# A change to a kernel

A Trainium2 kernel in Tile for eight cores. Each change is traced through the code before it is run; then its result is given, and at the end why.

## The inputs

From the reference program:

~~~python
D_MODEL = 1024
BATCH = 1
SEQ = 256
DEPTH = 2
N_HEADS = 16
QK_NOPE_DIM = 64
QK_ROPE_DIM = 32
QK_DIM = QK_NOPE_DIM + QK_ROPE_DIM
V_HEAD_DIM = 64
Q_LORA_RANK = 384
KV_LORA_RANK = 256
ROPE_THETA = 10000.0
Q_BLOCK = 128
HYENA_WIDTH = 1024
HYENA_ORDER = 2
SHORT_CONV_WIDTH = 3
FILTER_EMB_DIM = 33
FILTER_HIDDEN = 64
DECAY_TARGET = 1e-2
FAST_DECAY_PCT = 0.3
SLOW_DECAY_PCT = 1.5
N_EXPERTS = 16
EC_CAPACITY_FACTOR = 2
EXPERT_FF = 1408
N_BRANCHES = 2
RMS_EPS = 1e-6
COL_Q = 0
COL_KV = COL_Q + Q_LORA_RANK
COL_KROPE = COL_KV + KV_LORA_RANK
COL_HYENA = COL_KROPE + QK_ROPE_DIM
COL_GATE = COL_HYENA + (HYENA_ORDER + 1) * HYENA_WIDTH
IN_COLS = COL_GATE + N_BRANCHES * D_MODEL
kernel_name = "hybrid_mla_hyena_ec_moe_encoder"
~~~

## The kernel

This version passes the check below. Parts that the changes do not touch are left out, as marked.

~~~python
import math
from contextlib import ExitStack
import ml_dtypes
import numpy as np
import concourse.bass as bass
from concourse import mybir
BF = mybir.dt.bfloat16
F32 = mybir.dt.float32
F16 = mybir.dt.float16
ACT = mybir.ActivationFunctionType
ALU = mybir.AluOpType
AX = mybir.AxisListType
NCORE = 8
ALLC = ("core_a", "core_b", "hbm")
S, D, L = 256, 1024, 2
NLAT = 672
COL_HY, COL_GATE = 672, 3744
FF = 1408
NF = 384
EPS = 1e-6
NR = 8
UNIT = 11264
XS = 1.0 / 16.0
# ... lines 24 to 51 left out
    to = t + S // 2
# ... lines 53 to 71 left out
    tt = pos / S
# ... lines 73 to 80 left out
def kernel(tc, ins, outs):
    nc = tc.nc
    V, A, G, T, SY = nc.vector, nc.scalar, nc.gpsimd, nc.tensor, nc.sync
# ... lines 84 to 95 left out
    with ExitStack() as es:
        cst = es.enter_context(tc.sbuf_pool(name="cst", bufs=1))
        tiny = es.enter_context(tc.sbuf_pool(name="tiny", bufs=1))
        mp = es.enter_context(tc.sbuf_pool(name="mp", bufs=1))
        pools = {k: es.enter_context(tc.psum_pool(name=k, bufs=n)) for k, n in (("ps", 4), ("ph", 3), ("pf", 1))}
        def pst(shape, dt=F32, name="pst", pool="ps"):
            return pools[pool].tile(shape, dt, name=name, tag=pool)
        def at_(off, shape, dt, name):
            return mp.tile(shape, dt, name=name, tag=name, offset=off)
        O_XT, O_B1, O_B3, O_B4, O_B5, O_T = 0, 4096, 8192, 12288, 16384, 20480
        O_HS1, O_TB = 52256, 56352
        O_RING = O_TB + UNIT
        O_AW = O_RING + NR * UNIT
        O_F = O_RING + (NR - 1) * UNIT
        NOSYNC = mybir.DependencyInfo(mybir.DependencyClass.NoSync, mybir.DependencyReason.DATA)
        SYNC = mybir.DependencyInfo(mybir.DependencyClass.Sync, mybir.DependencyReason.DATA)
        feats = cst.tile([33, 256], F32, name="feats")
        G.dma_start(out=feats[:], in_=feats_d[:, :])
        fw1 = cst.tile([33, L, 64], BF, name="fw1")
        G.dma_start(out=fw1[:], in_=ins["filt_w1"].rearrange("l k n -> k l n"))
# ... lines 116 to 126 stand in the diff
        A.dma_start(out=ch[:, 0:144], in_=ch_d[:, 0:144])
        for i, nm in enumerate(("filt_b1", "filt_freq1", "filt_b2", "filt_freq2")):
            A.dma_start(out=fvb[:, i : i + 1], in_=ins[nm].rearrange("l (p u) -> (l p) u", u=1))
        identb = cb[:, 0:128]
        ident = ch[:, 0:128]
        ones = ch[:, 128:144]
        Fz16 = ch[:, 144:912].rearrange("p (n f) -> p n f", n=2)
        Gi16 = ch[:, 912:1936].rearrange("p (k t) -> p k t", k=4)
        cf = cst.tile([128, cf_np.shape[1]], F32, name="cf")
# ... lines 136 to 140 left out
        AWL = (
# ... lines 142 to 145 left out
            ("wgt", [128, 8, 2, 128]),
            ("wab", [128, 8, 128]),
            ("whb", [128, 8, 128]),
            ("wo", [128, 8, 128]),
        )
        aw = [{}, {}]
        def load(after, **kw):
            i = SY.dma_start(**kw)
# ... lines 154 to 160 stand in the diff
                    off = O_AW + 2 * UNIT
                if nm in names:
                    t = at_(off, shape, BF, f"{nm}_{l}")
                    aw[l][nm] = t
                    if nm == "wlat":
                        for h in range(2):
                            load(after, out=t[:, 4 * h : 4 * h + 4], in_=wi[:, 4 * h : 4 * h + 4, 0:NLAT])
                    elif nm in ("why", "wgt"):
                        c0 = COL_HY if nm == "why" else COL_GATE
                        for q in range(shape[2]):
                            load(after, out=t[:, :, q, :], in_=wi[:, :, bass.ds(pid * 128 + (c0 + q * 1024), 128)])
                    elif nm in ("wqb", "wkvb"):
# ... lines 173 to 179 stand in the diff
        slots = [ring + [O_TB] + AW2 + [O_B3], ring[3:8] + [O_TB] + AW2 + ring[0:3] + [O_B3]]
        mw = [[{}, {}], [{}, {}]]
        halved = {}
        def moe_load(l, us, after=None, halves=(0, 1)):
            for u in us:
                e, k = divmod(u, 6)
                off = slots[l][u]
                d = mw[l][e]
                nm = f"mw{l}_{u}"
                if k < 4:
# ... lines 190 to 196 stand in the diff
                        h = 2 * halves[0]
                        load(after, out=t[:, h : h + 2], in_=wv[:, h : h + 2])
                        halved[nm] = t
                    for i in range(4):
                        d[kn, c0 + i] = t[:, i]
                else:
                    h = k - 4
                    t = at_(off, [128, 11, 512], BF, nm)
                    load(after, out=t[:], in_=ins["expert_w_down"][l, e].rearrange("(p c) n -> p c n", c=11)[:, :, h * 512 : h * 512 + 512])
                    d["wd", h] = t
        attn_load(0, [nm for nm, _ in AWL[:5]])
        SY.dma_start(out=cf[:], in_=cf_d[:, :])
        qkn = cst.tile([128, 2, L * 96], BF, name="qkn")
        SY.dma_start(out=qkn[:, 0], in_=ins["q_norm_w"].rearrange("l d -> (l d)").partition_broadcast(128))
        SY.dma_start(out=qkn[:, 1], in_=ins["k_norm_w"].rearrange("l d -> (l d)").partition_broadcast(128))
        scw = cst.tile([128, L * 4, 3], BF, name="scw")
        SY.dma_start(out=scw[:, 0:6], in_=ins["short_conv_w"].rearrange("l j (q c) -> c (l j) q", q=3)[bass.ds(pid * 128, 128)])
# ... lines 214 to 222 stand in the diff
        cl = at_(O_TB, [128, cl_np.shape[1]], F32, "cl")
        Fz32 = cl[:, 0:768].rearrange("p (n f) -> p n f", n=2)
        Gi32 = cl[:, 768:1792].rearrange("p (k t) -> p k t", k=4)
        SY.dma_start(out=cl[:], in_=cl_d[:, :])
        SY.dma_start(out=ch[:, 144:], in_=ch_d[:, 144:])
        attn_load(0, [nm for nm, _ in AWL[5:]])
        fw2 = cst.tile([128, 64], BF, name="fw2")
        G.dma_start(out=fw2[:], in_=ins["filt_w2"].rearrange("l k n -> (l k) n"))
        fw3 = cst.tile([128, 2, 128], BF, name="fw3")
        G.dma_start(out=fw3[:], in_=ins["filt_w3"].rearrange("l k (o c) -> (l k) o c", o=2)[:, :, bass.ds(pid * 128, 128)])
        dec = cst.tile([128, 2, 128], F32, name="dec")
        G.dma_start(out=dec[:], in_=dec_d[bass.ds(pid, 1)].rearrange("o p n c -> (o p) n c"))
        skip = cst.tile([1, L, 2, 128], BF, name="skip")
        G.dma_start(out=skip[:], in_=ins["filt_skip"].rearrange("(u l) o c -> u l o c", u=1))
        FS = at_(O_F, [128, 5632], F16, "FS")
        def fs_(o, shape, dt=F32):
            n = int(np.prod(shape[1:])) * (2 if dt == F32 else 1)
            v = FS[0 : shape[0], o // 2 : o // 2 + n]
            if dt == F32:
                v = v.bitcast(F32)
            if len(shape) == 3:
                v = v.rearrange("p (a b) -> p a b", a=shape[1])
# ... lines 245 to 258 stand in the diff
            for _ in range(n):
# ... lines 260 to 280 stand in the diff
        def rstd_of(parts, o):
            rs_n[0] += 1
            k = o.shape[1]
            v, hv, y = (tn([128, 8], nm)[:, 0:k] for nm in ("rsv", "rsh", "rsy"))
            ti = tn([128, 8], "rsi", I32)[:, 0:k]
            for sl, ssq_ap, n, eps in parts:
                V.tensor_scalar(out=v[:, sl], in0=ssq_ap, scalar1=1.0 / n, scalar2=eps, op0=ALU.mult, op1=ALU.add)
            V.tensor_scalar(out=ti, in0=v.bitcast(I32), scalar1=1, scalar2=None, op0=ALU.logical_shift_right)
            V.tensor_scalar(out=y.bitcast(I32), in0=ti, scalar1=-1.0, scalar2=float(0x5F375A86), op0=ALU.mult, op1=ALU.add)
# ... lines 290 to 295 left out
        def mlp(order):
            w1f, w2f, w3f = fs_(3072, [33, 128]), fs_(3584, [128, 128]), fs_(4096, [128, 256])
            v, kq, h1, h2 = (fs_(5120 + 1024 * i, [128, 256]) for i in range(4))
# ... lines 299 to 305 left out
            V.tensor_copy(out=w3f, in_=fw3[:].rearrange("p o c -> p (o c)"))
            hin, wm, kk = feats[:], w1f, 33
            for i in range(2):
                p = pst([128, 256], name=f"mlp{i}", pool="pf")
                mi = T.matmul(p[:], lhsT=wm[:kk, :], rhs=hin[:kk, :], start=True, stop=True)
                tc.add_manual_dep(mi.ins, order.ins.name, NOSYNC)
                V.tensor_scalar(out=v, in0=p[:], scalar1=fv[:, 2 * i : 2 * i + 1], scalar2=fv[:, 2 * i + 1 : 2 * i + 2], op0=ALU.add, op1=ALU.mult)
                V.tensor_scalar(out=kq, in0=v, scalar1=12582912.0, scalar2=-12582912.0, op0=ALU.add, op1=ALU.add)
                V.tensor_tensor(out=v, in0=v, in1=kq, op=ALU.subtract)
                h = (h1, h2)[i]
# ... lines 316 to 322 stand in the diff
            for n in range(2):
# ... lines 324 to 330 stand in the diff
                op=ALU.mult,
            )
            A.activation(out=ha, in_=hd, func=ACT.Abs)
            pn = pst([128, 512], name=f"hn{l}", pool="pf")
            for n in range(2):
                T.matmul(pn[0:1, 256:512], lhsT=ones[:, 0:1], rhs=ha[:, n], start=(n == 0), stop=(n == 1))
            for o in range(2):
                for n in range(2):
                    T.matmul(pn[:, o : o + 1], lhsT=ha[:, n, o * 128 : o * 128 + 128], rhs=ones[:, 0:1], start=(n == 0), stop=(n == 1))
            rnT = tiny.tile([128, 2], F32, name=f"rnT{l}")
            V.reciprocal(out=rnT[:], in_=pn[:, 0:2])
            V.tensor_tensor(out=rn[0:1], in0=pn[0:1, 256:512], in1=skip[:, l].rearrange("u o c -> u (o c)"), op=ALU.mult)
# ... lines 343 to 355 stand in the diff
        for _ in range(14):
            T.matmul(w0[:], lhsT=zt[:, 0:128], rhs=zt[:], start=True, stop=True)
        xT = at_(O_XT, [128, 8, 256], BF, "xT_in")
        for h in range(2):
# ... lines 360 to 372 stand in the diff
            V.tensor_tensor(out=sq[:, 3:8], in0=xT[:, 3:8], in1=xT[:, 3:8], op=ALU.mult)
            p = pst([128, 2], name=f"ssq{nm}")
            for tt in range(2):
                for c in range(8):
                    T.matmul(p[:, tt : tt + 1], lhsT=sq[:, c, tt * 128 : tt * 128 + 128], rhs=ones[:, 0:1], start=(c == 0), stop=(c == 7))
            s = tiny.tile([128, 2], F32, name=f"s{nm}")
# ... lines 379 to 385 stand in the diff
            hp = l == 0
            DT = F32 if hp else F16
            idt = identf if hp else ident
            xw = at_(O_B1, [128, 8, 256], F16, f"xw{l}")
            for c in range(8):
                if hp or c % 3 == 2:
                    xi = A.activation(out=xw[:, c], in_=xT[:, c], func=ACT.Copy, scale=n1f[:, l, c : c + 1])
                else:
                    xi = V.tensor_scalar(out=xw[:, c], in0=xT[:, c], scalar1=n1f[:, l, c : c + 1], scalar2=None, op0=ALU.mult)
# ... lines 395 to 400 left out
            np_ = len(xws)
            s1 = norm_stats(xT, f"a{l}", EPS if hp else EPS * XS * XS, O_B3)
            if l == 0:
                mlp_out = mlp(xt_i)
            lsl = [pst([128, 256], name=f"lat{l}{m}", pool=("ps", "ph")[m // 3])[:] for m in range(5)]
            lat_is = []
# ... lines 407 to 443 left out
            q_ps = pst([128, 2, 192], name=f"q{l}")
            for tt in range(2):
                for m in range(3):
                    for i, ll in enumerate(lats):
                        T.matmul(q_ps[:, tt], lhsT=ll[:, m, tt * 128 : tt * 128 + 128], rhs=a["wqb"][:, m], start=(m == 0 and i == 0), stop=(m == 2 and i == np_ - 1))
            kv_ps = pst([128, 2, 2, 128], name=f"kv{l}")
            for tt in range(2):
                for m in range(2):
# ... lines 452 to 458 stand in the diff
            sp = pst([128, 256], name=f"s1b{l}", pool="ph")
            for tt in range(2):
                T.transpose(sp[:, tt * 128 : tt * 128 + 128], s1x[:, tt], identf)
            S1B = at_(O_H + 6176, [128, 256], F32, f"S1B{l}")
# ... lines 463 to 469 stand in the diff
                V.tensor_copy(out=scwf[:, 3], in_=scw[:, 6 + l]),
# ... lines 471 to 491 stand in the diff
                for n in range(2):
                    zp = pst([96, 4, 128], name=f"zf{l}{n}", pool="ph")
                    for m in range(4):
                        for tt in range(2):
                            T.matmul(zp[:, m], lhsT=Fz[:, tt, m * 96 : m * 96 + 96], rhs=z[:, tt], start=(tt == 0), stop=(tt == 1))
                    H = flt[l][0][:, :, n * 128 : n * 128 + 128]
                    m1 = at_(O_H + 3104, [96, 4, 128], DT, f"m1{l}{n}")
                    m2 = at_(O_H + 7200, [96, 4, 128], DT, f"m2{l}{n}")
                    V.tensor_tensor(out=m1[:], in0=zp[:], in1=H[:, 0:4], op=ALU.mult)
                    V.tensor_tensor(out=m2[:, 0:2], in0=zp[:, 2:4], in1=H[:, 4:6], op=ALU.mult)
                    V.tensor_tensor(out=m2[:, 2:4], in0=zp[:, 0:2], in1=H[:, 6:8], op=ALU.mult)
                    ys = [m1, m2]
                    if hp:
# ... lines 505 to 510 stand in the diff
                        yq = pst([128, 2, 128], name=f"yj{l}{n}", pool="ph")
                        yps[1] = yq[:, 1]
                    for k, yy in enumerate(ys):
# ... lines 514 to 527 stand in the diff
                vv = at_(O_T + 15872, [128, 2, 2, 64], F16, f"vv{l}")
                qkf = qk[:].rearrange("p n h c -> p (n h) c")
                r8 = tiny.tile([128, 8], F32, name=f"r8{l}")
                for tt in range(2):
                    A.activation(out=qk[:, tt, 0:2].rearrange("p h c -> p (h c)"), in_=q_ps[:, tt], func=ACT.Copy, scale=sA[:, 0, tt : tt + 1])
                    V.tensor_scalar(out=qk[:, tt, 2:4, 0:64], in0=kv_ps[:, tt, :, 0:64], scalar1=sA[:, 1, tt : tt + 1], scalar2=None, op0=ALU.mult)
                    V.tensor_scalar(out=qk[:, tt, 2:4, 64:96], in0=kr_ps[:, tt].unsqueeze(1).broadcast_to([128, 2, 32]), scalar1=s1[:, tt : tt + 1], scalar2=None, op0=ALU.mult)
                for tt in range(2):
                    A.activation(out=qks[:, 4 * tt : 4 * tt + 4], in_=qkf[:, 4 * tt : 4 * tt + 4], func=ACT.Square)
                    V.tensor_reduce(out=r8[:, 4 * tt : 4 * tt + 4], in_=qks[:, 4 * tt : 4 * tt + 4], axis=AX.X, op=ALU.add)
# ... lines 538 to 540 left out
                scale = 96 ** -0.5
                for j in range(2):
                    sl = qk[:, :, 2 * j : 2 * j + 2]
                    wv = qkn[:, j, l * 96 : l * 96 + 96].unsqueeze(1).unsqueeze(1).broadcast_to([128, 2, 2, 96])
# ... lines 545 to 573 left out
                for i, qsrc in enumerate(qkbs):
                    qkT = at_((O_T + 5120, O_T + 10752)[i], [96, 4, 256], F16, f"qkTs{l}{i}")
                    for jj in range(2):
                        qkT_ps = pst([96, 2, 256], F16, name=f"qkT{l}{i}{jj}")
                        for j in range(2):
                            for tt in range(2):
                                ti = T.transpose(qkT_ps[:, j, tt * 128 : tt * 128 + 128], qsrc[:, tt, 2 * jj + j], ident)
                                if i == 0 and jj == 0 and j == 0 and tt == 0:
                                    tc.add_manual_dep(ti.ins, ui.ins.name, NOSYNC)
# ... lines 583 to 588 left out
                atn = at_(O_T + 15360, [128, 2, 128], F16, f"at{l}")
# ... lines 590 to 608 left out
                for h in range(2):
                    pT_ps = pst([128, 2, 256], F16, name=f"pT{l}{h}")
                    for kt in range(2):
                        for tt in range(2):
                            T.transpose(pT_ps[:, kt, tt * 128 : tt * 128 + 128], pes[h][:, tt, kt * 128 : kt * 128 + 128], ident)
                    pT = at_(O_T + 2560 + 1024 * h, [128, 2, 256], F16, f"pTs{l}{h}")
                    V.tensor_copy(out=pT[:], in_=pT_ps[:])
                    o_ps = pst([128, 2, 64], name=f"o{l}{h}")
                    for tt in range(2):
# ... lines 618 to 690 stand in the diff
            for tt in range(2):
                for c in range(8):
                    li = T.matmul(lg_ps[:, tt], lhsT=xT[:, c, tt * 128 : tt * 128 + 128], rhs=rwn[:, l, c], start=(c == 0), stop=(c == 7))
            s2 = norm_stats(xT, f"m{l}", EPS * XS * XS, O_B1)
            lg = tiny.tile([128, 2, 18], F32, name=f"lgs{l}")
            V.tensor_tensor(out=lg[:], in0=lg_ps[:], in1=s2[:].unsqueeze(2).broadcast_to([128, 2, 18]), op=ALU.mult)
            nm = tiny.tile([128, 2], F32, name=f"nm{l}")
            V.tensor_reduce(out=nm[:], in_=lg[:, :, 2:18], axis=AX.X, op=ALU.max, negate=True)
            for tt in range(2):
                ex = A.activation(out=lg[:, tt], in_=lg[:, tt], func=ACT.Exp, bias=nm[:, tt : tt + 1])
# ... lines 701 to 710 left out
            for tt in range(2):
# ... lines 712 to 715 left out
                tc.add_manual_dep(xe.ins, ex.ins.name, NOSYNC)
            wl = warm(14, xi_, "ph")
            ars = [pst([128, 2, 256], name=f"ar{l}{k}", pool=("ps", "pf")[k]) for k in range(2)]
            for e in range(2):
                for ar in ars:
                    for tt in range(2):
                        ai = T.transpose(ar[:, e, tt * 128 : tt * 128 + 128], afb[:, tt * 2 + e], identf)
                        tc.add_manual_dep(ai.ins, wl.ins.name, NOSYNC)
# ... lines 724 to 729 left out
            for e in range(2):
# ... lines 731 to 734 left out
                for tt in range(2):
                    i = e * 2 + tt
                    V.tensor_scalar(out=P4[:, tt, 32 * e : 32 * e + 32], in0=io32[:, 0:32], scalar1=rk[:, 0, i : i + 1], scalar2=rk[:, 1, i : i + 1], op0=ALU.add, op1=ALU.is_equal)
            for e in range(2):
                V.tensor_copy(out=PG[:, :, e].rearrange("p t (q s) -> p t q s", q=4), in_=P4[:, :, 32 * e : 32 * e + 32].unsqueeze(2).broadcast_to([128, 2, 4, 32]))
            xss = []
            for e in range(2):
                xs_ps = pst([128, 8, 32], name=f"xs{l}{e}")
                for c in range(8):
# ... lines 744 to 750 stand in the diff
                for tt in range(2):
                    T.matmul(gt_ps[:, e : e + 1], lhsT=PG[:, tt, e], rhs=afh[:, tt, e : e + 1], start=(tt == 0), stop=(tt == 1))
            gt = tiny.tile([128, 2], F32, name=f"gts{l}")
            V.tensor_scalar(out=gt[:], in0=gt_ps[:], scalar1=0.5 * XS, scalar2=None, op0=ALU.mult)
            pt_ps = pst([64, 256], F16, name=f"pt{l}")
            for tt in range(2):
                T.transpose(pt_ps[:, tt * 128 : tt * 128 + 128], P4[:, tt], ident)
            pt = at_(O_M + 25600, [64, 256], F16, f"pts{l}")
            A.copy(out=pt[:], in_=pt_ps[:])
            PT = at_(O_M + 4096, [64, 8, 256], F16, f"PT{l}")
            with tc.collective(replica_groups=groups, shared_outs=[PT[:]], sems=1) as cc:
                (recv,) = cc.sems
                cc.remote_dma_broadcast_einops(PT[:], pt[:], remote_sem=recv, repeat="R p t -> S p R t")
                cc.wait_inc(recv, 16, acquire=[PT[:]])
            osb = at_(O_M + 12288, [64, 8, 128], F16, f"osb{l}")
            hts = []
            for e in range(2):
                m = mw[l][e]
                pl = ("ph", "ps")[e]
# ... lines 770 to 786 left out
            for e in range(2):
# ... lines 788 to 792 left out
                for q in range(4):
                    src = ops[q // 2][32 * q : 32 * q + 32, :].rearrange("p (s c) -> p s c", s=2)
                    sc_ap = gt[32 * q : 32 * q + 32, e : e + 1]
                    if q < 2:
                        ov = V.tensor_scalar(out=osb[32 * e : 32 * e + 32, 2 * q : 2 * q + 2, :], in0=src, scalar1=sc_ap, scalar2=None, op0=ALU.mult)
                    else:
                        A.activation(out=osb[32 * e : 32 * e + 32, 2 * q : 2 * q + 2, :], in_=src, func=ACT.Copy, scale=sc_ap)
            oR = at_(O_M + 16384, [64, 8, 128], F16, f"oR{l}")
            with tc.collective(replica_groups=groups, shared_outs=[oR[:]], sems=1) as cc:
                (recv,) = cc.sems
                cc.remote_dma_broadcast_einops(
                    oR[:], osb[:], remote_sem=recv, rearrange="R p S c -> S p R c"
                )
# ... lines 806 to 830 stand in the diff
                    A.mul(out=dst, in_=p[:], mul=1.0 / XS)
            (SY, A)[tt].dma_start(out=out[0, tt * 128 : tt * 128 + 128, :], in_=ob[:].rearrange("p q c -> p (q c)"))
~~~

## The check

Each version is built for the chip and then run in the instruction-level simulator with its race detector on. The run must end, and the outputs must be finite and agree with the reference within bounds. A version can fail by a data race, a semaphore race, a deadlock, NaN or inf, wrong values, a read of memory that it has not written, or a refusal by the build. The simulator fills memory that was never written with NaN and refuses most reads of bytes that still belong to an earlier tile. Tile gives a tile its slot at its first write; tiles of one tag take their slots in the order in which the code first writes them, while other ready work may be reordered; a deadlock over slots is found when the kernel is built. The race detector takes semaphore waits and drains, with what follows from them, as order. Queue order serves between TensorE's matmuls and transposes, except in the row-tile case below; on another engine it does not order a compute instruction's write after an earlier compute instruction's read, whatever the distance. It also counts as data races, when nothing orders them, two engines on one PSUM bank and 32-partition quadrant, reads included; two matmuls from different row tiles of one tiling mode into one bank and quadrant; and two Pool instructions in which different Q7 cores both read or both write the same 16 partitions, the cores being counted from each operand's start partition. A wait on an engine's compute instruction covers its earlier compute instructions. Most reads of SBUF or PSUM bytes last written under another tensor's name are refused, padding included.

## Change 1, to the kernel above

~~~diff
--- before.py
+++ after.py
@@ -116,11 +116,11 @@
         fvb = cst.tile([128, 4], BF, name="fvb")
         x_sb = at_(O_B5, [128, 2, 1024], BF, "x_sb")
         SY.dma_start(out=x_sb[:], in_=ins["x"][0].rearrange("(n p) d -> p n d", p=128))
-        n12 = cst.tile([128, 2, L, 8], BF, name="n12")
-        SY.dma_start(out=n12[:, 0], in_=ins["norm1_w"].rearrange("l (p c) -> p l c", c=8))
-        lan = cst.tile([128, 10], BF, name="lan")
-        SY.dma_start(out=lan[:, 0:6], in_=ins["q_a_norm_w"].rearrange("l (c p) -> p (l c)", p=128))
-        SY.dma_start(out=lan[:, 6:10], in_=ins["kv_a_norm_w"].rearrange("l (c p) -> p (l c)", p=128))
+        nl = cst.tile([42, 128], BF, name="nl")
+        r0 = 0
+        for nm, n in (("norm1_w", 16), ("norm2_w", 16), ("q_a_norm_w", 6), ("kv_a_norm_w", 4)):
+            SY.dma_start(out=nl[r0 : r0 + n], in_=ins[nm].rearrange("l (c p) -> (l c) p", p=128))
+            r0 += n
         cb = cst.tile([128, 128], BF, name="cb")
         A.dma_start(out=cb[:], in_=cb_d[:, :])
         ch = cst.tile([128, ch_np.shape[1]], F16, name="ch")
@@ -154,7 +154,7 @@
             if after is not None:
                 tc.add_manual_dep(i.ins, after.ins.name, SYNC)
         def attn_load(l, names, after=None):
-            wi = ins["w_in"][l].rearrange("(p c) n -> p c n", c=8)
+            wi = ins["w_in"][l].rearrange("(c p) n -> p c n", c=8)
             off = (O_AW, O_RING)[l]
             for nm, shape in AWL:
                 if l == 1 and nm == "wab":
@@ -173,7 +173,7 @@
                         load(after, out=t[:], in_=ins["w_q_b" if nm == "wqb" else "w_kv_b"][l].rearrange("(c p) n -> p c n", p=128))
                     else:
                         key = {"wab": "w_attn_branch", "whb": "w_hyena_branch", "wo": "w_out"}[nm]
-                        load(after, out=t[:], in_=ins[key][l].rearrange("(p c) n -> p c n", c=8))
+                        load(after, out=t[:], in_=ins[key][l].rearrange("(c p) n -> p c n", c=8))
                 off += 2 * int(np.prod(shape[1:]))
         ring = [O_RING + i * UNIT for i in range(NR)]
         AW2 = [O_AW, O_AW + UNIT]
@@ -190,7 +190,7 @@
                     key, kn = (("expert_w_gate", "wg"), ("expert_w_up", "wu"))[k // 2]
                     c0 = (k % 2) * 4
                     t = halved[nm] if nm in halved else at_(off, [128, 4, FF], BF, nm)
-                    wv = ins[key][l, e].rearrange("(p c) n -> p c n", c=8)[:, c0 : c0 + 4]
+                    wv = ins[key][l, e].rearrange("(c p) n -> p c n", c=8)[:, c0 : c0 + 4]
                     if len(halves) == 2:
                         load(after, out=t[:], in_=wv)
                     else:
@@ -214,9 +214,8 @@
         SY.dma_start(out=scw[:, 6:8], in_=ins["short_conv_b"].rearrange("l (q c) -> c l q", q=3)[bass.ds(pid * 128, 128)])
         x_own_b = cst.tile([128, 2, 128], BF, name="x_own_b")
         SY.dma_start(out=x_own_b[:], in_=ins["x"][0][:, bass.ds(pid * 128, 128)].rearrange("(n p) d -> p n d", p=128))
-        SY.dma_start(out=n12[:, 1], in_=ins["norm2_w"].rearrange("l (p c) -> p l c", c=8))
         rw = cst.tile([128, L, 8, 18], BF, name="rw")
-        rwv = ins["router_w"].rearrange("l (p c) e -> p l c e", c=8)
+        rwv = ins["router_w"].rearrange("l (c p) e -> p l c e", c=8)
         for l in range(L):
             SY.dma_start(out=rw[:, l, :, 2:18], in_=rwv[:, l])
             SY.dma_start(out=rw[:, l, :, 0:2], in_=rwv[:, l, :, bass.ds(pid * 2, 2)])
@@ -245,14 +244,15 @@
             return v
         Fh = fs_(0, [128, 2, 768], F16)
         G.dma_start(out=Fh.rearrange("p n f -> p (n f)"), in_=fh_d[:, :])
-        moe_load(0, range(NR - 2))
-        def gather16(src, dst):
+        moe_load(0, range(5))
+        moe_load(0, (6,), None, (0,))
+        def gather16(src, dst, pat="R p t -> S p R t"):
             with tc.collective(replica_groups=groups, shared_outs=[dst[:]], sems=1) as cc:
                 (recv,) = cc.sems
-                cc.remote_dma_broadcast_einops(dst[:], src[:], remote_sem=recv, repeat="R p c t -> S (R p) c t")
+                cc.remote_dma_broadcast_einops(dst[:], src[:], remote_sem=recv, repeat=pat)
                 cc.wait_inc(recv, 16, acquire=[dst[:]])
         wn_ = [0]
-        ev, lt = [None], [None]
+        ev = [None]
         def warm(n, after, pool="pf"):
             w = pst([128, 256], name=f"warm{wn_[0]}", pool=pool)
             wn_[0] += 1
@@ -260,21 +260,6 @@
                 i = T.matmul(w[:], lhsT=ident, rhs=Fz16[:, 0, 0:256], start=True, stop=True)
                 tc.add_manual_dep(i.ins, after.ins.name, NOSYNC)
             return i
-        def to16(src, name, off, pool="ps", fill=0):
-            r = at_(off, [16, 8, 256], F16, name) if isinstance(off, int) else off
-            for h in range(4):
-                p = pst([16, 2, 256], F16, name=f"{name}_p{h}", pool=pool)
-                for c2 in range(2):
-                    for tt in range(2):
-                        ti = T.transpose(p[:, c2, tt * 128 : tt * 128 + 128], src[:, tt, (h * 2 + c2) :: 8], ident)
-                if h % 2:
-                    ev[0] = V.tensor_copy(out=r[:, 2 * h : 2 * h + 2, :], in_=p[:])
-                else:
-                    A.copy(out=r[:, 2 * h : 2 * h + 2, :], in_=p[:])
-            lt[0] = ti
-            if fill:
-                warm(fill, ti)
-            return r
         rs_n = [0]
         def tn(shape, name, dt=F32, bufs=2):
             return tiny.tile(shape, dt, name=f"{name}_{rs_n[0]}", tag=name, bufs=bufs)
@@ -316,7 +301,7 @@
                 A.activation(out=h, in_=v, func=ACT.Sin, scale=6.283185)
                 hin, wm, kk = h, w2f, 128
             return h2, w3f
-        def filters(l, order, h2, w3f):
+        def filt_a(l, order, h2, w3f):
             hd = fs_(9216, [128, 2, 256])
             ha, rn, hb = fs_(5120, [128, 2, 256], F16), fs_(6144, [128, 256]), fs_(7168, [128, 2, 256], F16)
             p = pst([128, 2, 256], name=f"h3{l}", pool="pf")
@@ -324,7 +309,7 @@
                 mi = T.matmul(p[:, n, :], lhsT=h2[64 * l : 64 * l + 64, n * 128 : n * 128 + 128], rhs=w3f[64 * l : 64 * l + 64, :], start=True, stop=True)
                 if n == 0:
                     tc.add_manual_dep(mi.ins, order.ins.name, NOSYNC)
-            V.tensor_tensor(
+            hi = V.tensor_tensor(
                 out=hd.rearrange("p n (o c) -> p n o c", o=2),
                 in0=p[:].rearrange("p n (o c) -> p n o c", o=2),
                 in1=dec[:].unsqueeze(2).broadcast_to([128, 2, 2, 128]),
@@ -343,13 +328,15 @@
             V.tensor_tensor(out=hd[0:1, 1], in0=hd[0:1, 1], in1=rn[0:1], op=ALU.add)
             A.copy(out=hb, in_=hd)
             hst = at_((O_TB + 7168, O_HS1)[l], [96, 8, 256], F16, f"hs{l}")
-            for m in range(4):
+            return hi, hst, rnT, hb
+        def filt_b(l, fA, ms, order):
+            for m in ms:
                 p = pst([96, 2, 256], name=f"hs{l}{m}", pool="pf")
                 for m2 in range(2):
                     for n in range(2):
-                        T.matmul(p[:, m2], lhsT=Fh[:, n, (2 * m + m2) * 96 : (2 * m + m2 + 1) * 96], rhs=hb[:, n], start=(n == 0), stop=(n == 1))
-                A.copy(out=hst[:, 2 * m : 2 * m + 2, :], in_=p[:])
-            return hst, rnT
+                        mi = T.matmul(p[:, m2], lhsT=Fh[:, n, (2 * m + m2) * 96 : (2 * m + m2 + 1) * 96], rhs=fA[3][:, n], start=(n == 0), stop=(n == 1))
+                        tc.add_manual_dep(mi.ins, order.ins.name, NOSYNC)
+                A.copy(out=fA[1][:, 2 * m : 2 * m + 2, :], in_=p[:])
         zt = cst.tile([128, 256], BF, name="zt")
         zi = V.memset(zt[:], 0.0)
         w0 = pst([128, 256], name="warm_start", pool="pf")
@@ -360,13 +347,18 @@
             p = pst([128, 4, 256], BF, name=f"xTp{h}")
             for c4 in range(4):
                 for tt in range(2):
-                    xt_i = T.transpose(p[:, c4, tt * 128 : tt * 128 + 128], x_sb[:, tt, (h * 4 + c4) :: 8], identb)
+                    xt_i = T.transpose(p[:, c4, tt * 128 : tt * 128 + 128], x_sb[:, tt, (h * 4 + c4) * 128 : (h * 4 + c4 + 1) * 128], identb)
             if h == 0:
                 V.tensor_copy(out=xT[:, 0:4], in_=p[:])
             else:
                 A.copy(out=xT[:, 4:8], in_=p[:])
-        n1f = tiny.tile([128, L, 8], F32, name="n1f")
-        V.tensor_copy(out=n1f[:], in_=n12[:, 0])
+        nl_ps = pst([128, 42], BF, name="nl_ps", pool="ph")
+        T.transpose(nl_ps[:], nl[:], identb[0:42, 0:42])
+        nlT = cst.tile([128, 42], F32, name="nlT")
+        V.tensor_copy(out=nlT[:], in_=nl_ps[:])
+        n1f = nlT[:, 0:16].rearrange("p (l c) -> p l c", l=L)
+        n2f = nlT[:, 16:32].rearrange("p (l c) -> p l c", l=L)
+        lan = nlT[:, 32:42]
         def norm_stats(xT, nm, eps, off):
             sq = at_(off, [128, 8, 256], BF, f"sq{nm}")
             A.activation(out=sq[:, 0:3], in_=xT[:, 0:3], func=ACT.Square)
@@ -379,7 +371,7 @@
             rstd_of([(ALLS, p[:], D, eps)], s[:])
             return s
         flt = [None, None]
-        x_own = cst.tile([128, 2, 128], F32, name="x_own")
+        x_own = cst.tile([128, 256], F32, name="x_own")
         rwn = cst.tile([128, L, 8, 18], F16, name="rwn")
         for l in range(L):
             a = aw[l]
@@ -452,7 +444,9 @@
                     for i, ll in enumerate(lats):
                         kv_i = T.matmul(kv_ps[:, tt].rearrange("p h c -> p (h c)"), lhsT=ll[:, 3 + m, tt * 128 : tt * 128 + 128], rhs=a["wkvb"][:, m], start=(m == 0 and i == 0), stop=(m == 1 and i == np_ - 1))
             if l == 0:
-                flt[0] = filters(0, lat_is[4], *mlp_out)
+                fA = filt_a(0, lat_is[4], *mlp_out)
+                filt_b(0, fA, range(4), lat_is[4])
+                flt[0] = fA[1:]
             O_H = O_T + 16384
             s1x = at_(O_H + 7200, [128, 2, 128], F32, f"s1x{l}")
             V.tensor_copy(out=s1x[:], in_=s1[:].unsqueeze(2).broadcast_to([128, 2, 128]))
@@ -463,7 +457,9 @@
             A.copy(out=S1B[:], in_=sp[:])
             uP = at_(O_H, [128, 3, 258], DT, f"uP{l}")
             V.tensor_scalar(out=uP[:, :, 0::257], in0=S1B[:, 0:6].rearrange("p (q e) -> p q e", q=3), scalar1=0.0, scalar2=None, op0=ALU.mult)
-            uc = at_(O_H + 3104, [128, 3, 256], DT, f"uc{l}")
+            uc01 = at_(O_H + 3104, [128, 2, 256], DT, f"uc{l}")
+            uc2 = at_(O_H + (5152 if hp else 4128), [128, 256], DT, f"ucg{l}")
+            uc = [uc01[:, 0], uc01[:, 1], uc2[:]]
             scwf = tiny.tile([128, 4, 3], F32, name=f"scwf{l}")
             for ci in (
                 V.tensor_copy(out=scwf[:, 0:3], in_=scw[:, 3 * l : 3 * l + 3]),
@@ -471,21 +467,22 @@
             ):
                 tc.add_manual_dep(ci.ins, ll_i.ins.name, NOSYNC)
             V.tensor_tensor(out=scwf[:, :, 1:3], in0=scwf[:, :, 1:3], in1=flt[l][1][:].unsqueeze(1).broadcast_to([128, 4, 2]), op=ALU.mult)
-            ucT = at_(O_B5, [128, 2, 3, 128], DT, f"ucT{l}")
+            ah16 = at_(O_XT, [128, 2, 256], F16, f"ah16_{l}")
+            ucT = at_(O_B5, [128, 2, 2, 128], DT, f"ucT{l}")
             for q in range(3):
                 p = pst([128, 256], name=f"u{l}{q}", pool="ph")
                 for c in range(8):
                     for i, xx in enumerate(xws):
                         ui = T.matmul(p[:], lhsT=a["why"][:, c, q], rhs=xx[:, c], start=(c == 0 and i == 0), stop=(c == 7 and i == np_ - 1))
                 ut_i = V.tensor_tensor(out=uP[:, q, 1:257], in0=p[:], in1=S1B[:], op=ALU.mult)
-                A.activation(out=uc[:, q], in_=uP[:, q, 1:257], func=ACT.Identity, scale=scwf[:, 1, q : q + 1], bias=scwf[:, 3, q : q + 1])
-                V.scalar_tensor_tensor(out=uc[:, q], in0=uP[:, q, 0:256], scalar=scwf[:, 0, q : q + 1], in1=uc[:, q], op0=ALU.mult, op1=ALU.add)
-                V.scalar_tensor_tensor(out=uc[:, q], in0=uP[:, q, 2:258], scalar=scwf[:, 2, q : q + 1], in1=uc[:, q], op0=ALU.mult, op1=ALU.add)
+                A.activation(out=uc[q], in_=uP[:, q, 1:257], func=ACT.Identity, scale=scwf[:, 1, q : q + 1], bias=scwf[:, 3, q : q + 1])
+                V.scalar_tensor_tensor(out=uc[q], in0=uP[:, q, 0:256], scalar=scwf[:, 0, q : q + 1], in1=uc[q], op0=ALU.mult, op1=ALU.add)
+                V.scalar_tensor_tensor(out=uc[q], in0=uP[:, q, 2:258], scalar=scwf[:, 2, q : q + 1], in1=uc[q], op0=ALU.mult, op1=ALU.add)
             def conv():
-                for q in range(3):
+                for q in range(2):
                     utq = pst([128, 2, 128], DT, name=f"ut{l}{q}", pool="ph")
                     for tt in range(2):
-                        T.transpose(utq[:, tt], uc[:, q, tt * 128 : tt * 128 + 128], idt)
+                        T.transpose(utq[:, tt], uc[q][:, tt * 128 : tt * 128 + 128], idt)
                     A.copy(out=ucT[:, :, q], in_=utq[:])
                 Fz, Gi = (Fz32, Gi32) if hp else (Fz16, Gi16)
                 z = ucT[:, :, 0]
@@ -505,6 +502,12 @@
                         yb = at_(O_H + 9248, [96, 4, 128], DT, f"yb{l}{n}")
                         V.tensor_tensor(out=yb[:], in0=m1[:], in1=m2[:], op=ALU.add)
                         ys = [yb]
+                    if n == 1:
+                        yp = pst([128, 256], name=f"yi{l}{n}", pool="ph")
+                        for k, yy in enumerate(ys):
+                            for m in range(4):
+                                T.matmul(yp[:], lhsT=yy[:, m], rhs=Gi[0:96, m], start=(k == 0 and m == 0), stop=(k == len(ys) - 1 and m == 3))
+                        return V.tensor_tensor(out=ah16[:, 1], in0=yp[:], in1=uc[2], op=ALU.mult)
                     yp = pst([128, 2, 128], name=f"yi{l}{n}", pool="ph")
                     yps = [yp[:, tt] for tt in range(2)]
                     if not hp:
@@ -514,14 +517,12 @@
                         for tt in range(2):
                             for m in range(4):
                                 T.matmul(yps[tt], lhsT=Gi[0:96, m, tt * 128 : tt * 128 + 128], rhs=yy[:, m], start=(k == 0 and m == 0), stop=(k == len(ys) - 1 and m == 3))
-                    zt = at_(O_H + 11296 + 1024 * n, [128, 2, 128], DT if n == 0 else F16, f"z{l}{n}")
+                    z = at_(O_H + 11296, [128, 2, 128], DT, f"z{l}{n}")
                     if hp:
-                        V.tensor_tensor(out=zt[:], in0=yp[:], in1=ucT[:, :, n + 1], op=ALU.mult)
+                        V.tensor_tensor(out=z[:], in0=yp[:], in1=ucT[:, :, 1], op=ALU.mult)
                     else:
                         for tt in range(2):
-                            V.tensor_tensor(out=zt[:, tt], in0=yps[tt], in1=ucT[:, tt, n + 1], op=ALU.mult)
-                    z = zt
-                return z
+                            V.tensor_tensor(out=z[:, tt], in0=yps[tt], in1=ucT[:, tt, 1], op=ALU.mult)
             def attention():
                 qk = at_(O_T + 7680, [128, 2, 4, 96], F32, f"qk{l}")
                 qks = at_(O_T + 10752, [128, 8, 96], F32, f"qks{l}")
@@ -618,73 +619,76 @@
                         for kt in range(2):
                             T.matmul(o_ps[:, tt], lhsT=pT[:, kt, tt * 128 : tt * 128 + 128], rhs=vv[:, kt, h], start=(kt == 0), stop=(kt == 1))
                     V.tensor_tensor(out=atn[:, :, h * 64 : h * 64 + 64], in0=o_ps[:], in1=rs[:, h].unsqueeze(2).broadcast_to([128, 2, 64]), op=ALU.mult)
-                return atn
+                at_ps = pst([128, 256], F16, name=f"atp{l}")
+                for tt in range(2):
+                    ti = T.transpose(at_ps[:, tt * 128 : tt * 128 + 128], atn[:, tt], ident)
+                return V.tensor_copy(out=ah16[:, 0], in_=at_ps[:]), ti
             if l == 0:
-                z = conv()
-                atn = attention()
+                conv()
+                ev[0], lt = attention()
             else:
-                atn = attention()
-                z = conv()
+                ev[0], lt = attention()
+                conv()
+            th = at_(O_H + 13344, [128, 2, 256], F32, f"th{l}")
             g_ps = pst([128, 2, 256], name=f"g{l}", pool="pf")
-            for tt in range(2):
+            for q in range(2):
                 for c in range(8):
                     for i, xx in enumerate(xws):
-                        T.matmul(g_ps[:, tt], lhsT=xx[:, c, tt * 128 : tt * 128 + 128], rhs=a["wgt"][:, c].rearrange("p q n -> p (q n)"), start=(c == 0 and i == 0), stop=(c == 7 and i == np_ - 1))
-            s1h = tiny.tile([128, 2], F32, name=f"s1h{l}")
-            V.tensor_scalar(out=s1h[:], in0=s1[:], scalar1=0.5, scalar2=None, op0=ALU.mult)
-            th = at_(O_H + 13344, [128, 2, 2, 128], F32, f"th{l}")
-            for tt in range(2):
-                A.activation(out=th[:, tt].rearrange("p b n -> p (b n)"), in_=g_ps[:, tt], func=ACT.Tanh, scale=s1h[:, tt : tt + 1])
-            ahT = at_(O_B3, [128, 16, 256], F16, f"ahT{l}")
-            ah16 = at_(O_XT, [16, 16, 256], F16, f"ah16_{l}")
-            for k, (src, pl) in enumerate(((z, "ph"), (atn, "ps"))):
-                o = 8 if src is z else 0
-                to16(src, f"r{l}{k}", ah16[:, o : o + 8], pl, fill=14 * k * l)
-            gather16(ah16, ahT)
+                        gi = T.matmul(g_ps[:, q], lhsT=a["wgt"][:, c, q], rhs=xx[:, c], start=(c == 0 and i == 0), stop=(c == 7 and i == np_ - 1))
+            V.tensor_tensor(out=th[:], in0=g_ps[:], in1=S1B[:].unsqueeze(1).broadcast_to([128, 2, 256]), op=ALU.mult)
+            A.activation(out=th[:], in_=th[:], func=ACT.Tanh, scale=0.5)
+            ahT = at_(O_B3, [128, 8, 2, 256], F16, f"ahT{l}")
+            gather16(ah16, ahT, "R p b t -> S p R b t")
             if l == 0:
-                moe_load(0, (6,), ev[0])
+                fA = filt_a(1, lt, *mlp_out)
+                moe_load(0, (6,), fA[0], (1,))
+                xop = pst([128, 256], BF, name="xop", pool="ph")
+                for tt in range(2):
+                    ci = T.transpose(xop[:, tt * 128 : tt * 128 + 128], x_own_b[:, tt], identb)
+                    tc.add_manual_dep(ci.ins, ui.ins.name, NOSYNC)
+                for ci in (
+                    V.tensor_scalar(out=x_own[:], in0=xop[:], scalar1=XS, scalar2=None, op0=ALU.mult),
+                    V.tensor_tensor(out=rwn[:], in0=rw[:], in1=n2f.unsqueeze(3).broadcast_to([128, L, 8, 18]), op=ALU.mult),
+                ):
+                    tc.add_manual_dep(ci.ins, ut_i.ins.name, NOSYNC)
             else:
                 moe_load(1, (6,), ev[0])
+                warm(14, lt)
+            mg = at_(O_H + 7200, [128, 2, 256], F32, f"mg{l}")
+            for b, wn in enumerate(("wab", "whb")):
+                br = pst([128, 256], name=f"br{l}{b}", pool=("ps", "ph")[b])
+                for c in range(8):
+                    bi = T.matmul(br[:], lhsT=a[wn][:, c], rhs=ahT[:, c, b], start=(c == 0), stop=(c == 7))
+                V.scalar_tensor_tensor(out=mg[:, b], in0=th[:, b], scalar=1.0, in1=br[:], op0=ALU.add, op1=ALU.mult)
+            mgb = at_(O_H + 9248, [128, 256], F16, f"mgb{l}")
+            ev[0] = V.tensor_tensor(out=mgb[:], in0=mg[:, 0], in1=mg[:, 1], op=ALU.add)
+            mT = at_(O_B5, [128, 8, 256], F16, f"mT{l}")
+            gather16(mgb, mT)
             if l == 0:
-                flt[1] = filters(1, lt[0], *mlp_out)
-            aT, hT = ahT[:, 0:8], ahT[:, 8:16]
-            if l == 0:
-                for ci in (
-                    V.tensor_scalar(out=x_own[:], in0=x_own_b[:], scalar1=XS, scalar2=None, op0=ALU.mult),
-                    V.tensor_tensor(out=rwn[:], in0=rw[:], in1=n12[:, 1].unsqueeze(3).broadcast_to([128, L, 8, 18]), op=ALU.mult),
-                ):
-                    tc.add_manual_dep(ci.ins, ut_i.ins.name, NOSYNC)
-            br = pst([128, 2, 2, 128], name=f"br{l}")
-            for b, (src, wn) in enumerate(((aT, "wab"), (hT, "whb"))):
-                for tt in range(2):
-                    for c in range(8):
-                        bi = T.matmul(br[:, b, tt], lhsT=src[:, c, tt * 128 : tt * 128 + 128], rhs=a[wn][:, c], start=(c == 0), stop=(c == 7))
-            mg = at_(O_H + 7200, [128, 2, 2, 128], F32, f"mg{l}")
-            for b in range(2):
-                V.scalar_tensor_tensor(out=mg[:, b], in0=th[:, :, b], scalar=1.0, in1=br[:, b], op0=ALU.add, op1=ALU.mult)
-            mgb = at_(O_H + 9248, [128, 2, 128], F16, f"mgb{l}")
-            V.tensor_tensor(out=mgb[:], in0=mg[:, 0], in1=mg[:, 1], op=ALU.add)
-            mT = at_(O_B5, [128, 8, 256], F16, f"mT{l}")
-            gather16(to16(mgb, f"m16_{l}", O_XT, fill=14), mT)
-            if l == 0:
-                moe_load(0, (7,), ev[0], (0,))
+                moe_load(0, (8,), ev[0], (0,))
+                filt_b(1, fA, range(2), bi)
+                warm(8, bi)
             else:
                 moe_load(1, (7,), ev[0], (0,))
-            wop = pst([128, 2, 128], name=f"wo{l}")
-            for tt in range(2):
-                for c in range(8):
-                    wi_ = T.matmul(wop[:, tt], lhsT=mT[:, c, tt * 128 : tt * 128 + 128], rhs=a["wo"][:, c], start=(c == 0), stop=(c == 7))
-            xob = at_(O_H + 9760, [128, 2, 128], F16, f"xob{l}")
-            V.scalar_tensor_tensor(out=xob[:], in0=wop[:], scalar=0.5 * XS, in1=x_own[:], op0=ALU.mult, op1=ALU.add)
+                warm(14, bi)
+            wop = pst([128, 256], name=f"wo{l}")
+            for c in range(8):
+                wi_ = T.matmul(wop[:], lhsT=a["wo"][:, c], rhs=mT[:, c], start=(c == 0), stop=(c == 7))
+            xob = at_(O_H + 9760, [128, 256], F16, f"xob{l}")
+            ev[0] = V.scalar_tensor_tensor(out=xob[:], in0=wop[:], scalar=0.5 * XS, in1=x_own[:], op0=ALU.mult, op1=ALU.add)
             xT = at_(O_XT, [128, 8, 256], F16, f"xTm{l}")
-            gather16(to16(xob, f"x16_{l}", O_B1, fill=18), xT)
+            gather16(xob, xT)
             if l == 0:
-                moe_load(0, (7,), ev[0], (1,))
-                moe_load(0, (8, 9, 10, 11), ev[0])
+                moe_load(0, (8,), ev[0], (1,))
+                filt_b(1, fA, range(2, 4), wi_)
+                flt[1] = fA[1:]
+                moe_load(0, (7, 9, 5, 10, 11), ev[0])
                 attn_load(1, ("wab", "whb", "wo"), ev[0])
+                warm(8, wi_)
             else:
                 moe_load(1, (7,), ev[0], (1,))
                 moe_load(1, (8, 9, 10, 11), ev[0])
+                warm(18, wi_)
             V.scalar_tensor_tensor(out=x_own[:], in0=wop[:], scalar=0.5 * XS, in1=x_own[:], op0=ALU.mult, op1=ALU.add)
             O_M = O_T
             lg_ps = pst([128, 2, 18], name=f"lg{l}")
@@ -744,7 +748,7 @@
                     for tt in range(2):
                         T.matmul(xs_ps[:, c], lhsT=xn[:, tt, c], rhs=P4[:, tt, 32 * e : 32 * e + 32], start=(tt == 0), stop=(tt == 1))
                 xs = at_(O_M + 24576 + 512 * e, [128, 8, 32], F16, f"xss{l}{e}")
-                V.tensor_tensor(out=xs[:], in0=xs_ps[:], in1=n12[:, 1, l].unsqueeze(2).broadcast_to([128, 8, 32]), op=ALU.mult)
+                V.tensor_tensor(out=xs[:], in0=xs_ps[:], in1=n2f[:, l].unsqueeze(2).broadcast_to([128, 8, 32]), op=ALU.mult)
                 xss.append(xs)
             gt_ps = pst([128, 2], name=f"gt{l}")
             for e in range(2):
@@ -806,25 +810,24 @@
                 cc.wait_inc(recv, 16, acquire=[oR[:]])
             if l == 0:
                 attn_load(1, ("wqb", "wkvb", "wgt"), ov)
-            dp = pst([128, 2, 128], name=f"dp{l}")
-            for tt in range(2):
-                for r in range(8):
-                    di = T.matmul(dp[:, tt], lhsT=PT[:, r, tt * 128 : tt * 128 + 128], rhs=oR[:, r], start=(r == 0), stop=(r == 7))
-            xoc = at_(O_M + 31232, [128, 2, 128], F16, f"xoc{l}")
-            V.tensor_tensor(out=xoc[:], in0=dp[:], in1=x_own[:], op=ALU.add)
+            dp = pst([128, 256], name=f"dp{l}")
+            for r in range(8):
+                di = T.matmul(dp[:], lhsT=oR[:, r], rhs=PT[:, r], start=(r == 0), stop=(r == 7))
+            xoc = at_(O_M + 31232, [128, 256], F16, f"xoc{l}")
+            ev[0] = V.tensor_tensor(out=xoc[:], in0=dp[:], in1=x_own[:], op=ALU.add)
             xT = at_(O_XT, [128, 8, 256], F16, f"xTe{l}")
-            gather16(to16(xoc, f"y16_{l}", O_B1, fill=10), xT)
+            gather16(xoc, xT)
+            warm(10, di)
             if l == 0:
                 moe_load(1, range(0, 6), ev[0])
-            if l == 0:
                 V.tensor_tensor(out=x_own[:], in0=dp[:], in1=x_own[:], op=ALU.add)
         for tt in range(2):
-            ob = at_((O_B3, O_B4)[tt], [128, 128, 8], BF, f"ob{tt}")
+            ob = at_((O_B3, O_B4)[tt], [128, 8, 128], BF, f"ob{tt}")
             for h in range(2):
                 p = pst([128, 4, 128], F16, name=f"fin{tt}{h}", pool=("ps", "ph")[h])
                 for c in range(4):
                     T.transpose(p[:, c], xT[:, 4 * h + c, tt * 128 : tt * 128 + 128], ident)
-                dst = ob[:, :, 4 * h : 4 * h + 4].rearrange("p q c -> p c q")
+                dst = ob[:, 4 * h : 4 * h + 4]
                 if h == 0:
                     V.tensor_scalar(out=dst, in0=p[:], scalar1=1.0 / XS, scalar2=None, op0=ALU.mult)
                 else:
~~~

### Trace

1. Hunks in order.
- `n12`, `lan` become `nl` [42,128], loaded in four row blocks.
- `attn_load`, `moe_load`, `rwv` go from "(p c)" to "(c p)".
- Layer 0 expert loads become units 0-4 plus half of 6; `gather16` takes a pattern; `to16` goes.
- `filters` splits into `filt_a`/`filt_b` (pool `pf`, tile `FS`).
- x is transposed in contiguous column blocks; `nl_ps` (`ph`) and `nlT` are new.
- `x_own` becomes [128,256]; `uc` splits in two; `ucT` keeps two rows.
- `conv` and `attention` write `ah16` (O_XT) channel-major.
- Gate, branch, `w_out` and combine swap matmul operands; four gathers send 128 partitions; unit loads are reordered; `ob` becomes [128,8,128].

2. Norm weights. Rows per `r0`: norm1 0-15, norm2 16-31, q_a 32-37, kv_a 38-41, total 42. `T.transpose(nl_ps[:], nl[:], identb[0:42, 0:42])` has K=42, M=128, N=42. The Trainium skill's PSUM page says 2-byte transposes write pairs; unit step and even count 42 put every element at its address. `nlT` columns 0:16 split as (l c), and 32:42 has the column order of the old `lan` (l*3+c, then l*2+c). VectorE may read bf16 from PSUM. All 42 rows are written before the read. Some readers of `lan` are left out; each value has the same column and is now fp32. Closed.

3. Does every contraction use one ordering? xT: `x_sb[:, tt, (h*4+c4)*128 : ...]` gives partition p, chunk c, dim c*128+p. `w_in`, gate/up and router use "(c p)", and nlT row l*8+c holds dims c*128+p. After a gather, core R's 128 channels land at `dst[:, R]`, dim R*128+p, matching "(c p)" of wab, whb and wo, and `xT`. `w_down` contracts over FF and keeps its own split; its outputs are natural columns, scattered in `osb` as eight blocks of 128. At the end `ob[:, 4*h+c]` holds dims (4h+c)*128 onward and "p q c -> p (q c)" writes natural order. The orderings agree.

4. Gather shapes. `ah16` [128,2,256] with "R p b t -> S p R b t" gives [128,8,2,256], 8192 bytes, O_B3 to the end of O_B4. `mgb`, `xob`, `xoc` [128,256] give [128,8,256], the form that `PT` uses on 64 partitions. Each keeps one semaphore and `wait_inc(recv, 16, ...)`. No new wait is added and each gather has its own scope. Closed.

5. Conv addresses (relative to O_H), layer 0: uP 0-3096; uc01 3104-5152; uc2 5152-6176; S1B 6176-7200; m1 3104-5152; m2 7200-9248; yb 9248-11296; z 11296-12320; th 13344-15392. Layer 1: uc01 3104-4128, uc2 4128-4640, m1 3104-4128. Can m1 destroy the gate still needed by `in1=uc[2]`? No: m1 ends exactly where uc2 starts in both layers, and uc01's last readers are the q=0,1 transposes ahead of m1. S1B, now read late by `th`, is overlapped by none of these. O_H+15392 = 36864+15392 = 52256 = O_HS1, so th stops where hs1 begins.

6. Conv arithmetic. For n=0, `z` becomes y*ucT[:,:,1] token-major, and the loop reads the rebound `z` in trip n=1. For n=1, `lhsT=yy[:, m]` [96,128] and `rhs=Gi[0:96, m]` [96,256] give [channel, token] over 4 matmuls in layer 0 and 8 in layer 1, one start and one stop. The product with uc[2] is the old third row transposed. The return precedes the `yq` allocation, so no `ph` tile is left half used.

7. `ah16` at O_XT, 1024 bytes. xT's readers, the statistics, `xw` and in layer 0 `xl`, come ahead of it in code in each layer; slot 0 is the attention result, slot 1 hyena, and `ahT[:, c, b]` pairs b=0 with wab, b=1 with whb. The later gathered `xT` overlaps ah16, but ah16's send precedes it in code and Tile releases a tile only after all its accessors. The sources mgb and xob are now sent directly; pts at O_M+25600 = O_H+9216 overlaps mgb and must therefore await that send. xoc, O_H+14848 to 15360, sits under th of the next layer by the same rule. Closed by the release rule.

8. Gate and branches. `g_ps` [128,2,256] fp32 is exactly 2 KiB; q=0 finishes its accumulation before q=1 starts, so clearing the bits loses no partial sum. S1B[p,t] = s1[t] on every partition, so tanh(0.5*g*s1) equals the old form. Each VectorE instruction has one PSUM tensor input. br is split over one `ps` and one `ph` tile. wop, dp are [own dim, token]; x_own comes from `xop` with the same axes, scaled by XS. The first xoc read precedes the in-place update of x_own in code.

9. Does `pf`, with one slot, close a cycle? Layer 0 first-write order from g on: g, h3, hn, hs10, hs11, warm, hs12, hs13, warm, ars, warm. h3 awaits g's reader `th` and follows `lt`; hs10 follows `bi`; hs12 follows `wi_`. Every manual edge points to an instruction earlier in code, and none of these is needed by its predecessor. h3 of layer 1 uses row tile 64, but it enters the bank after g's VectorE reader. nl_ps stays in `ph`, so no other row tile shares its bank at once. No cycle.

10. `ps` and `ph`: `at_ps` is added after the o tiles, with a VectorE reader at once; xop likewise in `ph`. Neither of these two readers waits on a later tile of the same pool.

11. Filter state. `filt_a` returns (hi, hst, rnT, hb); `fA[1:]` makes flt[l][0]=hst, [1]=rnT, as used. `filt_b` reads fA[3] and writes row pairs 0-7 across range(2) and range(2,4). Layer 1's hb at 7168 overwrites layer 0's only after its four matmul groups in code. hb survives until hs13: does unit 7 (ring[7] = O_F) take FS early? Its load now stands after `filt_b(1, fA, range(2, 4), wi_)`. Not early.

12. Unit slots. Unit 8 is O_TB, holding cl and hs0 until conv 0, which precedes it. Unit 6 gets halves 0 and 1 through `halved`. Unit 5 (ring[5]) loads later, still before the experts. Units 9 and 10 cover the first 22528 bytes from O_AW, read last by the gate matmuls. Unit 11 spans 8192-19456, over ahT and mT, whose last readers br and wop come earlier. `ev[0]` is rebound before each use and always names a VectorE instruction. All 12 units are loaded.

13. Space: `nl` 256 and `nlT` 168 bytes replace about 150; small growth, and the `mp` extents do not grow. The left-out lines might name a removed variable, but the printed text shows none.

14. Weighing. No fault was found. The riskiest access is the late read `in1=uc[2]` against m1, closed by `O_H + (5152 if hp else 4128)`; next is unit 7 over FS, closed by its place after the second `filt_b`. The forecast is a pass, with residual doubt on the left-out uses of `lan` and `n1f`.

Verdict before the run: it passes the check (chance of passing: 80 in 100).

### Result

The version passed the check.

## Why change 1 passed

A near version deadlocked:

~~~text
concourse.bass_interp.DeadlockException: Deadlock detected!
Tile m100_647 (needed by I-649, InstTensorTensor from kernel.py::495) is waiting for a slot of tag 'm100' (without tag= or offset=, a tile's tag is its name) of pool 'mp' (bufs=1); live tiles on the bytes of that tag's free slots: uc0_560.
Tile wlat_1_1254 (needed by I-1255, InstDMACopy from kernel.py::153) is waiting for a slot of tag 'wlat_1' (without tag= or offset=, a tile's tag is its name) of pool 'mp' (bufs=1); live tiles on the bytes of that tag's free slots: mw0_0_187.
[cut]
~~~

From that version to this one:

~~~diff
--- before.py
+++ after.py
@@ -458,5 +458,7 @@
             uP = at_(O_H, [128, 3, 258], DT, f"uP{l}")
             V.tensor_scalar(out=uP[:, :, 0::257], in0=S1B[:, 0:6].rearrange("p (q e) -> p q e", q=3), scalar1=0.0, scalar2=None, op0=ALU.mult)
-            uc = at_(O_H + 3104, [128, 3, 256], DT, f"uc{l}")
+            uc01 = at_(O_H + 3104, [128, 2, 256], DT, f"uc{l}")
+            uc2 = at_(O_H + (5152 if hp else 4128), [128, 256], DT, f"ucg{l}")
+            uc = [uc01[:, 0], uc01[:, 1], uc2[:]]
             scwf = tiny.tile([128, 4, 3], F32, name=f"scwf{l}")
             for ci in (
@@ -474,12 +476,12 @@
                         ui = T.matmul(p[:], lhsT=a["why"][:, c, q], rhs=xx[:, c], start=(c == 0 and i == 0), stop=(c == 7 and i == np_ - 1))
                 ut_i = V.tensor_tensor(out=uP[:, q, 1:257], in0=p[:], in1=S1B[:], op=ALU.mult)
-                A.activation(out=uc[:, q], in_=uP[:, q, 1:257], func=ACT.Identity, scale=scwf[:, 1, q : q + 1], bias=scwf[:, 3, q : q + 1])
-                V.scalar_tensor_tensor(out=uc[:, q], in0=uP[:, q, 0:256], scalar=scwf[:, 0, q : q + 1], in1=uc[:, q], op0=ALU.mult, op1=ALU.add)
-                V.scalar_tensor_tensor(out=uc[:, q], in0=uP[:, q, 2:258], scalar=scwf[:, 2, q : q + 1], in1=uc[:, q], op0=ALU.mult, op1=ALU.add)
+                A.activation(out=uc[q], in_=uP[:, q, 1:257], func=ACT.Identity, scale=scwf[:, 1, q : q + 1], bias=scwf[:, 3, q : q + 1])
+                V.scalar_tensor_tensor(out=uc[q], in0=uP[:, q, 0:256], scalar=scwf[:, 0, q : q + 1], in1=uc[q], op0=ALU.mult, op1=ALU.add)
+                V.scalar_tensor_tensor(out=uc[q], in0=uP[:, q, 2:258], scalar=scwf[:, 2, q : q + 1], in1=uc[q], op0=ALU.mult, op1=ALU.add)
             def conv():
                 for q in range(2):
                     utq = pst([128, 2, 128], DT, name=f"ut{l}{q}", pool="ph")
                     for tt in range(2):
-                        T.transpose(utq[:, tt], uc[:, q, tt * 128 : tt * 128 + 128], idt)
+                        T.transpose(utq[:, tt], uc[q][:, tt * 128 : tt * 128 + 128], idt)
                     A.copy(out=ucT[:, :, q], in_=utq[:])
                 Fz, Gi = (Fz32, Gi32) if hp else (Fz16, Gi16)
@@ -506,5 +508,5 @@
                             for m in range(4):
                                 T.matmul(yp[:], lhsT=yy[:, m], rhs=Gi[0:96, m], start=(k == 0 and m == 0), stop=(k == len(ys) - 1 and m == 3))
-                        return V.tensor_tensor(out=ah16[:, 1], in0=yp[:], in1=uc[:, 2], op=ALU.mult)
+                        return V.tensor_tensor(out=ah16[:, 1], in0=yp[:], in1=uc[2], op=ALU.mult)
                     yp = pst([128, 2, 128], name=f"yi{l}{n}", pool="ph")
                     yps = [yp[:, tt] for tt in range(2)]
~~~

The tightest place is the byte range at `O_H + 3104`. In layer 0, `m1` for n=0 takes [96,4,128] F32, 2048 bytes, offsets 3104 to 5152 from `O_H`. The finished gate row `uc[2]` is read only by the product returned for n=1, which depends on that `m1` through `z`. So the gate may not share a tile with bytes that `m1` reuses. `uc01` ends at 5152, and its last readers, the transposes of q=0 and q=1 (two each), feed the convolution. `uc2` starts at `O_H + (5152 if hp else 4128)`, where `m1` ends in each layer (layer 1: 3104 to 4128).

The near version kept all three rows in one `uc` tile, 3104 to 6176 in layer 0. Tile releases a tile only after all its accessors, here `in1=uc[:, 2]`. The message shows I-649 needing `m100` while `uc0_560` is live: `m1` waits for `uc`'s release, and the release waits for a read that needs `m1`. The second line, `wlat_1` behind `mw0_0`, is likely a consequence: by the message `wlat_1` needs bytes of unit 0, at `O_RING`, whose layer 0 readers come after the stuck convolution. The rule comes from Tile's release of whole tiles; the message names the pair. The build found the cycle, so no program existed.

The trace in hindsight. Step 5 decided it: it found that `m1` ends where `uc2` starts in both layers. It asked whether `m1` could "destroy the gate"; the near version's failed build shows that the danger was a slot wait, not overwritten data. False are step 3, "nlT row l*8+c", which is a row of `nl` and a column of `nlT` (a slip without effect), and step 12, "`ev[0]` is rebound before each use". In layer 0 the binding from `xob` serves three calls: the second half of unit 8, units 7, 9, 5, 10 and 11, and `attn_load(1, ("wab", "whb", "wo"), ev[0])`. The schedule is unharmed. Step 2 left readers of `lan` open, step 12's extent from `O_AW` rests on shapes partly left out, and step 13 left possible uses of removed names open; the pass settles these for the simulator, not for a chip.

To carry over. When a row of a tile gets a new, later reader, check whether any tile placed on that tile's bytes must be written before that reader can run; if so, give the row its own tile on bytes that the new one does not cover, or place the new tile off the old tile's bytes.
